# Splitting the expert-row gathers of two picks into a two-partition and a 126-partition indirect DMA, with the tail indices staged by the sync queue

A Trainium2 kernel in raw Bass, reviewed for correctness before it was run.

## The reference

~~~python
import math
import jax, jax.numpy as jnp
from jax import lax
import numpy as np
D_MODEL = 1024
BATCH = 1
SEQ = 128
DEPTH = 1
DEC_BATCH = 1
DEC_SEQ = 128
PAST_LEN = 128
GRID_W = 64
EPS = 1e-6
SSM_WIDTH = D_MODEL // 2
SSM_GROUP = 16
SSM_GROUPS = SSM_WIDTH // SSM_GROUP
SSM_STATE = 64
MLA_HEADS = 8
QK_NOPE = 64
QK_ROPE = 32
V_DIM = 64
Q_RANK = 384
KV_RANK = 256
MLA_WIDTH = MLA_HEADS * V_DIM
MIX_WIDTH = SSM_WIDTH + MLA_WIDTH
IN_WIDTH = SSM_WIDTH + Q_RANK + KV_RANK + QK_ROPE
IN_SPLITS = (SSM_WIDTH, SSM_WIDTH + Q_RANK, SSM_WIDTH + Q_RANK + KV_RANK)
ROPE_BASE = 10000.0
Q_BLOCK = 128
N_KEYS = 128
N_EXPERTS = N_KEYS * N_KEYS
PEER_HEADS = 8
PEER_TOPK = 16
KEY_DIM = 128
TOKEN_BLOCK = 128
kernel_name = "hymba_s5_mla_peer_prefix_dit"
F32 = jnp.float32
def rmsnorm(x, g):
    xf = x.astype(F32)
    y = xf * lax.rsqrt(jnp.mean(xf * xf, axis=-1, keepdims=True) + EPS)
    return (y * g.astype(F32)).astype(x.dtype)
def modulation(cvec, w_mod, b_mod):
    m = jax.nn.silu(cvec) @ w_mod + b_mod
    return jnp.split(m[..., None, :], 6, axis=-1)
def modulate(x, g, shift, scale):
    return rmsnorm(x, g) * (1 + scale) + shift
def axial_rope_tables(n_tokens):
    n_rows = n_tokens // GRID_W
    rows = jnp.repeat(jnp.arange(n_rows, dtype=F32), GRID_W)
    cols = jnp.tile(jnp.arange(GRID_W, dtype=F32), n_rows)
    half = QK_ROPE // 2
    inv_freq = 1.0 / (ROPE_BASE ** (jnp.arange(0, half, 2, dtype=F32) / half))
    ang_r = rows[:, None] * inv_freq
    ang_c = cols[:, None] * inv_freq
    ang = jnp.concatenate([ang_r, ang_r, ang_c, ang_c], axis=-1)
    return jnp.cos(ang), jnp.sin(ang)
def apply_rope(x, cos, sin):
    xs = x.reshape(x.shape[:-1] + (2, 2, QK_ROPE // 4))
    rot = jnp.stack([-xs[..., 1, :], xs[..., 0, :]], axis=-2).reshape(x.shape)
    return (x * cos + rot * sin).astype(x.dtype)
def cmul(ar, ai, br, bi):
    return ar * br - ai * bi, ar * bi + ai * br
def s5_discretise(lam_re, lam_im, log_dt):
    dt = jnp.exp(log_dt.astype(F32))[:, None]
    lr, li = lam_re.astype(F32), lam_im.astype(F32)
    mag = jnp.exp(lr * dt)
    ab_re, ab_im = mag * jnp.cos(li * dt), mag * jnp.sin(li * dt)
    den = lr * lr + li * li
    f_re, f_im = cmul(ab_re - 1.0, ab_im, lr / den, -li / den)
    return ab_re, ab_im, f_re, f_im
def s5_combine(e1, e2):
    a1r, a1i, b1r, b1i = e1
    a2r, a2i, b2r, b2i = e2
    ar, ai = cmul(a2r, a2i, a1r, a1i)
    br, bi = cmul(a2r, a2i, b1r, b1i)
    return ar, ai, br + b2r, bi + b2i
def s5_scan(uf, b_re, b_im, lam_re, lam_im, log_dt, h0, reverse):
    ab_re, ab_im, f_re, f_im = s5_discretise(lam_re, lam_im, log_dt)
    bu_re = jnp.einsum('btgp,gnp->btgn', uf, b_re.astype(F32))
    bu_im = jnp.einsum('btgp,gnp->btgn', uf, b_im.astype(F32))
    bu_re, bu_im = cmul(f_re, f_im, bu_re, bu_im)
    if h0 is not None:
        h_re0, h_im0 = cmul(ab_re, ab_im, h0[0].astype(F32), h0[1].astype(F32))
        edge = -1 if reverse else 0
        bu_re = bu_re.at[:, edge].add(h_re0)
        bu_im = bu_im.at[:, edge].add(h_im0)
    a_re = jnp.broadcast_to(ab_re, bu_re.shape)
    a_im = jnp.broadcast_to(ab_im, bu_im.shape)
    _, _, h_re, h_im = lax.associative_scan(s5_combine, (a_re, a_im, bu_re, bu_im),
                                            reverse=reverse, axis=1)
    return h_re, h_im
def s5_mixer(u, p, h0_state):
    B, T, _ = u.shape
    uf = u.astype(F32).reshape(B, T, SSM_GROUPS, SSM_GROUP)
    y = uf * p['ssm_d'].astype(F32).reshape(SSM_GROUPS, SSM_GROUP)
    finals = []
    for d, reverse in ((0, False), (1, True)):
        init = None if h0_state is None else (h0_state[:, d, 0], h0_state[:, d, 1])
        h_re, h_im = s5_scan(uf, p['ssm_b_re'][d], p['ssm_b_im'][d], p['ssm_lam_re'][d],
                             p['ssm_lam_im'][d], p['ssm_log_dt'][d], init, reverse)
        y = y + (jnp.einsum('btgn,gpn->btgp', h_re, p['ssm_c_re'][d].astype(F32))
                 - jnp.einsum('btgn,gpn->btgp', h_im, p['ssm_c_im'][d].astype(F32)))
        edge = 0 if reverse else -1
        finals.append(jnp.stack([h_re[:, edge], h_im[:, edge]], axis=1))
    state = jnp.stack(finals, axis=1)
    yg = jax.nn.gelu(y.reshape(B, T, SSM_WIDTH))
    out = yg * jax.nn.sigmoid(yg @ p['w_glu'].astype(F32))
    return out.astype(u.dtype), state.astype(u.dtype)
def attend(q, k, v):
    B, T, H, dk = q.shape
    dv = v.shape[-1]
    nb = T // Q_BLOCK
    qb = q.reshape(B, nb, Q_BLOCK, H, dk).transpose(1, 0, 2, 3, 4)
    scale = dk ** -0.5
    def one_block(qblk):
        s = jnp.einsum('bqhd,bshd->bhqs', qblk, k).astype(F32) * scale
        w = jax.nn.softmax(s, axis=-1).astype(v.dtype)
        return jnp.einsum('bhqs,bshd->bqhd', w, v)
    o = lax.map(one_block, qb)
    return o.transpose(1, 0, 2, 3, 4).reshape(B, T, H * dv)
def peer(h, w_query, sub_keys, u_table, v_table):
    B, T, D = h.shape
    x = h.reshape(B * T, D)
    q = (x @ w_query).reshape(-1, PEER_HEADS, 2, KEY_DIM)
    s = jnp.einsum('nhid,hikd->nhik', q, sub_keys).astype(F32)
    top_s, top_i = lax.top_k(s, PEER_TOPK)
    cand_s = (top_s[..., 0, :, None] + top_s[..., 1, None, :]).reshape(-1, PEER_HEADS, PEER_TOPK * PEER_TOPK)
    cand_i = (top_i[..., 0, :, None] * N_KEYS + top_i[..., 1, None, :]).reshape(-1, PEER_HEADS, PEER_TOPK * PEER_TOPK)
    best_s, pos = lax.top_k(cand_s, PEER_TOPK)
    idx = jnp.take_along_axis(cand_i, pos, axis=-1)
    g = jax.nn.softmax(best_s, axis=-1)
    nblk = x.shape[0] // TOKEN_BLOCK
    def one_block(args):
        xb, ib, gb = args
        act = jax.nn.gelu(jnp.einsum('nd,nhkd->nhk', xb, u_table[ib]).astype(F32)) * gb
        return jnp.einsum('nhk,nhkd->nd', act.astype(xb.dtype), v_table[ib])
    out = lax.map(one_block, (x.reshape(nblk, TOKEN_BLOCK, D),
                              idx.reshape(nblk, TOKEN_BLOCK, PEER_HEADS, PEER_TOPK),
                              g.reshape(nblk, TOKEN_BLOCK, PEER_HEADS, PEER_TOPK)))
    return out.reshape(B, T, D)
def trunk_layer(x, cvec, p, rope=None, ctx=None):
    B, T, _ = x.shape
    sh1, sc1, g1, sh2, sc2, g2 = modulation(cvec, p['w_mod'], p['b_mod'])
    h = modulate(x, p['norm1'], sh1, sc1)
    u, c_q, c_kv, k_rope = jnp.split(h @ p['w_in'], IN_SPLITS, axis=-1)
    ssm_out, ssm_state = s5_mixer(u, p, None if ctx is None else ctx[2])
    q = (rmsnorm(c_q, p['q_norm']) @ p['w_uq']).reshape(B, T, MLA_HEADS, QK_NOPE + QK_ROPE)
    ckv = rmsnorm(c_kv, p['kv_norm'])
    if ctx is None:
        ckv_all, krope_all = ckv, k_rope
    else:
        cos, sin = rope
        q = jnp.concatenate([q[..., :QK_NOPE],
                             apply_rope(q[..., QK_NOPE:], cos[:, None, :], sin[:, None, :])], axis=-1)
        ckv_all = jnp.concatenate([ctx[0].astype(ckv.dtype), ckv], axis=1)
        krope_all = jnp.concatenate([ctx[1].astype(k_rope.dtype), apply_rope(k_rope, cos, sin)], axis=1)
    S = ckv_all.shape[1]
    k_nope = (ckv_all @ p['w_uk']).reshape(B, S, MLA_HEADS, QK_NOPE)
    v = (ckv_all @ p['w_uv']).reshape(B, S, MLA_HEADS, V_DIM)
    k = jnp.concatenate([k_nope, jnp.broadcast_to(krope_all[:, :, None, :], (B, S, MLA_HEADS, QK_ROPE))], axis=-1)
    attn = attend(q, k, v)
    mix = jnp.concatenate([ssm_out, attn], axis=-1) @ p['w_out']
    x = x + g1 * mix
    h2 = modulate(x, p['norm2'], sh2, sc2)
    x = x + g2 * peer(h2, p['w_query'], p['sub_keys'], p['u_table'], p['v_table'])
    return x, ckv, k_rope, ssm_state
def setup_inputs(seed: int = 0) -> dict:
    key = jax.random.key(seed)
    ks = list(jax.random.split(key, 40))
    cnt = [0]
    def nk():
        cnt[0] += 1
        return ks[cnt[0] - 1]
    def nrm(shape, s):
        return s * jax.random.normal(nk(), shape, F32)
    L, G, N, P, D = DEPTH, SSM_GROUPS, SSM_STATE, SSM_GROUP, D_MODEL
    return {
        'x_prompt': nrm((BATCH, SEQ, D), 1.0),
        'x_sample': nrm((DEC_BATCH, DEC_SEQ, D), 1.0),
        'c': nrm((DEC_BATCH, D), 1.0),
        'cache_ckv': nrm((DEC_BATCH, L, PAST_LEN, KV_RANK), 1.0),
        'cache_krope': nrm((DEC_BATCH, L, PAST_LEN, QK_ROPE), 1.0),
        'state_ssm': nrm((DEC_BATCH, L, 2, 2, G, N), 0.5),
        'c_ctx': nrm((D,), 1.0),
        'w_mod': nrm((L, D, 6 * D), 0.5 * D ** -0.5),
        'b_mod': nrm((L, 6 * D), 0.02),
        'norm1': 1.0 + nrm((L, D), 0.02),
        'w_in': nrm((L, D, IN_WIDTH), D ** -0.5),
        'ssm_lam_re': -0.5 + nrm((L, 2, G, N), 0.01),
        'ssm_lam_im': jnp.pi * jnp.arange(N, dtype=F32) + nrm((L, 2, G, N), 0.01),
        'ssm_log_dt': jax.random.uniform(nk(), (L, 2, G), F32, math.log(1e-3), math.log(1e-1)),
        'ssm_b_re': nrm((L, 2, G, N, P), (2 * P) ** -0.5),
        'ssm_b_im': nrm((L, 2, G, N, P), (2 * P) ** -0.5),
        'ssm_c_re': nrm((L, 2, G, P, N), (2 * N) ** -0.5),
        'ssm_c_im': nrm((L, 2, G, P, N), (2 * N) ** -0.5),
        'ssm_d': nrm((L, SSM_WIDTH), 1.0),
        'w_glu': nrm((L, SSM_WIDTH, SSM_WIDTH), SSM_WIDTH ** -0.5),
        'q_norm': 1.0 + nrm((L, Q_RANK), 0.02),
        'w_uq': nrm((L, Q_RANK, MLA_HEADS * (QK_NOPE + QK_ROPE)), Q_RANK ** -0.5),
        'kv_norm': 1.0 + nrm((L, KV_RANK), 0.02),
        'w_uk': nrm((L, KV_RANK, MLA_HEADS * QK_NOPE), KV_RANK ** -0.5),
        'w_uv': nrm((L, KV_RANK, MLA_HEADS * V_DIM), KV_RANK ** -0.5),
        'w_out': nrm((L, MIX_WIDTH, D), MIX_WIDTH ** -0.5),
        'norm2': 1.0 + nrm((L, D), 0.02),
        'w_query': nrm((L, D, PEER_HEADS * 2 * KEY_DIM), D ** -0.5),
        'sub_keys': nrm((L, PEER_HEADS, 2, N_KEYS, KEY_DIM), KEY_DIM ** -0.5),
        'u_table': nrm((L, N_EXPERTS, D), D ** -0.5),
        'v_table': nrm((L, N_EXPERTS, D), 0.5),
        'final_norm': 1.0 + nrm((D,), 0.02),
    }
def reference(x_prompt, x_sample, c, cache_ckv, cache_krope, state_ssm, c_ctx,
              w_mod, b_mod, norm1, w_in, ssm_lam_re, ssm_lam_im, ssm_log_dt,
              ssm_b_re, ssm_b_im, ssm_c_re, ssm_c_im, ssm_d, w_glu, q_norm, w_uq,
              kv_norm, w_uk, w_uv, w_out, norm2, w_query, sub_keys, u_table, v_table,
              final_norm):
    cos, sin = axial_rope_tables(x_sample.shape[1])
    yp, ys = x_prompt, x_sample
    ckv_list, krope_list, ssm_list = [], [], []
    for l in range(DEPTH):
        p = {
            'w_mod': w_mod[l], 'b_mod': b_mod[l], 'norm1': norm1[l], 'w_in': w_in[l],
            'ssm_lam_re': ssm_lam_re[l], 'ssm_lam_im': ssm_lam_im[l], 'ssm_log_dt': ssm_log_dt[l],
            'ssm_b_re': ssm_b_re[l], 'ssm_b_im': ssm_b_im[l], 'ssm_c_re': ssm_c_re[l],
            'ssm_c_im': ssm_c_im[l], 'ssm_d': ssm_d[l], 'w_glu': w_glu[l],
            'q_norm': q_norm[l], 'w_uq': w_uq[l], 'kv_norm': kv_norm[l], 'w_uk': w_uk[l],
            'w_uv': w_uv[l], 'w_out': w_out[l], 'norm2': norm2[l], 'w_query': w_query[l],
            'sub_keys': sub_keys[l], 'u_table': u_table[l], 'v_table': v_table[l],
        }
        yp, ckv_l, krope_l, ssm_l = trunk_layer(yp, c_ctx, p)
        ckv_list.append(ckv_l)
        krope_list.append(krope_l)
        ssm_list.append(ssm_l)
        ys, _, _, _ = trunk_layer(ys, c, p, rope=(cos, sin),
                                  ctx=(cache_ckv[:, l], cache_krope[:, l], state_ssm[:, l]))
    y_prompt = rmsnorm(yp, final_norm)
    y_sample = rmsnorm(ys, final_norm)
    new_ckv = jnp.stack(ckv_list, axis=1)
    new_krope = jnp.stack(krope_list, axis=1)
    new_ssm = jnp.stack(ssm_list, axis=1)
    return (y_prompt, y_sample, new_ckv, new_krope, new_ssm)
_drawn_inputs = setup_inputs
def setup_inputs(seed=0):
    import zlib
    import numpy as np
    out = dict(_drawn_inputs(seed))
    spreads = {}
    factors = {'cache_ckv': 2.805,
     'cache_krope': 4.693,
     'norm1': 2.883,
     'ssm_lam_re': 4.461,
     'q_norm': 8.0,
     'kv_norm': 3.133,
     'norm2': 4.052,
     'final_norm': 2.902}
    for name, (base, spread) in spreads.items():
        noise = np.random.default_rng([zlib.crc32(name.encode()), seed]).standard_normal(out[name].shape)
        drawn = base * np.exp(spread * noise) if base else spread * noise
        out[name] = __import__('jax').numpy.asarray(drawn.astype(out[name].dtype))
    for name, factor in factors.items():
        out[name] = (out[name] * factor).astype(out[name].dtype)
    return out
~~~

## The kernel before

This version passed the check below.

Parts that the change does not touch are left out, as marked.

~~~python
import math
from contextlib import ExitStack
import numpy as np
import concourse.bass as bass
from concourse import mybir
F32 = mybir.dt.float32
U32 = mybir.dt.uint32
ALU = mybir.AluOpType
ACT = mybir.ActivationFunctionType
AX = mybir.AxisListType
P = 128
G = 2
D = 1024
KD = D // P
EPS = 1e-6
SSM = 512
SG, SN, SP_ = 32, 64, 16
TILES = SG * SN // P
DT = 2 * TILES
NC = SSM // P
STEP = 4
CHUNKS = P // STEP
SL = CHUNKS + 1
POWERS = 10
QR, KVR, ROPE, NOPE, VD = 384, 256, 32, 64, 64
QKV = QR + ROPE + KVR
HEADS = 8
QK = NOPE + ROPE
SCALE = QK ** -0.5
PH, TOPK, NKEYS = 8, 16, 128
HI = PH * 2
PICKS = PH * TOPK
BATCH = 4
NB = PICKS // BATCH
NU = G * NB
DEEP = 12
SLOTS = 16
UNITS = 8
UP = PICKS * G // UNITS
PAGE = 2048
MAGIC = 12582912.0
INV_2PI = 1.0 / (2.0 * math.pi)
C1 = 6.28125
C2 = 2.0 * math.pi - C1
LOW = -3.0e38
TWO_PI = 6.283185
LATE, LATE2, SPARE = 16, 17, 18
RING = 4096
PAGES = [(f"mod0.{k}", (0, 1, 2, 3, 4, 5, 0, 1)[k]) for k in range(8)]
PAGES += [("in_u.0", 2), ("in_u.1", 3), ("qkv.0", 4), ("qkv.1", 5), ("qkv.2", 0), ("mod1.0", 1), ("uq", 6), ("ukv", 7)]
PAGES += [(f"mod1.{k}", 1 + k % 3) for k in range(1, 8)] + [("glu", 3), ("out0.1", 1)]
PAGES += [("mod2a.0", 15), ("out1.1", 14), ("out0.0", 2), ("mod2a.1", 8), ("out1.0", 13), ("mod2a.2", 9), ("mod2a.3", 15), ("query0.0", 8), ("query0.1", 9)]
PAGES += [(f"mod2b.{i}", (15, 3)[i % 2]) for i in range(4)]
PAGES += [("query1.0", LATE2), ("query1.1", LATE), ("query2.0", 1), ("query2.1", 14), ("query3.0", 8), ("query3.1", 9)]
ORDER = {name: n for n, (name, _) in enumerate(PAGES)}
SCORED = [0, 0, 1, 2, 4, 5, 3, 6, 7]
BY_TANH = [28, 29, 30, 31]
LAST = PICKS * G - 1
CUBE, ROOT = 0.044715, math.sqrt(2.0 / math.pi)
FIRST_SEARCH = [15, 16, 17, 18, 20, 21, 22, 24, 25, 27]
SEARCH = {2: (54, 1), 3: (77, 2)} | {u: (32 * u - 30, 2) for u in range(4, 8)}
def row_plan():
    free = [SPARE, 15, 3, 4, 5, 2, 13]
    arriving = {11: 0, 45: 15, 54: 6, 55: 7, 89: 1, 90: 14, 97: 8}
    rows, before, uses, queue = [], [], [], [(p, None) for p in free]
    count = {}
    for pick in range(PICKS * G):
        if pick in arriving:
            queue.insert(0, (arriving[pick], None))
        page_, prior = queue.pop(0)
        rows.append(page_)
        before.append(prior)
        count[page_] = count.get(page_, 0) + 1
        uses.append(count[page_])
        if pick - 2 in ADDED:
            queue.append((rows[pick - 2], pick - 2))
        if pick not in ADDED and (page_ != 15 or pick >= 45):
            queue.append((page_, pick))
    return rows, before, uses
ADDED = [2, 5, 9, 13] + list(range(41, 96, 4))
def summed_rank(pick):
    return pick + 1 - added_rank(pick)
def added_rank(pick):
    return sum(p <= pick for p in ADDED)
def bank_plan():
    order = [("mq0", 5), ("xT_0_0", 6), ("xT_0_1", 7), ("xT_1_0", 0), ("xT_1_1", 1), ("mcol", 4), ("W_0_0", 2), ("W_0_1", 3),
             ("W_1_0", 5), ("W_1_1", 4), ("u_0", 6), ("u_1", 7), ("u_2", 2), ("u_3", 3),
             ("W_2_0", 4), ("W_2_1", 5), ("cq_0", 6), ("kv_0", 7), ("W_3_0", 2), ("W_3_1", 3), ("mq1", 3), ("K", 4)]
    five = [1, 2, 6, 7, 0]
    names = ["cqT_0", "ckvT_0", "q_0_0", "q_0_1", "k0", "v0", "qT_0_0", "qT_0_1", "kT_0_0", "kT_0_1", "s_0_0", "s_0_1"]
    order += [(n, five[i % 5]) for i, n in enumerate(names)]
    order += [("pT_0_0", 7), ("pT_0_1", 1), ("row_g1_0_0", 0), ("row_g1_0_1", 6), ("glu0", 4), ("at0", 2)]
    order += [("mix_0_0", 0), ("mix_0_1", 7), ("mq2a", 3), ("mcs", 1), ("mcc", 2), ("glu1", 6), ("cq_1", 4), ("kv_1", 5),
              ("h2T_0_0", 1), ("h2T_0_1", 2), ("mq2b", 3), ("qry_0_0a", 6), ("sc_0_0a", 7), ("qry_0_0b", 1), ("sc_0_0b", 2),
              ("hlast", 7), ("back_0_0", 6), ("back_0_1", 7), ("mix_1_0", 2), ("mix_1_1", 6)]
    four = [7, 4, 5, 3]
    names = ["cqT_1", "ckvT_1", "q_1_0", "q_1_1", "qry_0_1", "k1", "sc_0_1", "k2", "v1", "v2", "kT_1_0", "kT_1_1", "kT_2_0", "kT_2_1",
# ... lines 98 to 100 left out
             "row_g2_0_0", "row_g2_0_1", "row_g2_1_0", "row_g2_1_1"]
    order += [(n, four[i % 4]) for i, n in enumerate(names)]
    order += [(f"acc_{g}_{h}", 2 * g + h) for g in range(G) for h in range(2)]
    plan, uses = {}, [0] * 8
# ... lines 105 to 108 left out
VEC = {"sh1": 0, "sc1": 1, "g1": 2, "sh2": 3, "sc2": 4, "g2": 5}
CONSTS = [("ccol", KD * G), ("lam", 3 * DT), ("h0", 4 * DT), ("dcol", NC), ("n1col", KD), ("n2col", KD), ("qncol", 3), ("kvcol", 2),
          ("iota", TOPK), ("chunk", SL), ("ident", P), ("phase", P), ("rope", 2 * ROPE)]
def layer(nc, x_prompt, x_sample, consts_in, powers_in, w_mod01, w_mod2, b_mod, w_in_u, w_in_qkv, bmat, cmat,
          w_glu, w_uq, kv_norm, w_ukv, w_out, w_query, keys, uv_table,
          final_norm, cache_ckv, cache_krope,
          y_prompt, y_sample, new_ckv, new_krope, new_ssm):
    plan = bank_plan()
    ROW, ROW_BEFORE, ROW_USE = row_plan()
    with ExitStack() as ctx:
        def sb(name, shape, dt=F32):
            return ctx.enter_context(nc.sbuf_tensor(name, shape, dt))
        def sem(name):
            return ctx.enter_context(nc.semaphore(name))
        WIN0 = 8 * PAGE
        Y0 = WIN0 + 128 + 4096
        Z0 = Y0 + 2 * DT * 6 * SP_
        TAB0 = Z0 + 2 * 4 * 8 * 2 * SL
        U0 = TAB0 + 2 * DT * SL
        MEM = U0 + 1024
        TOK1 = 15 * PAGE
        mem = sb("mem", [P, MEM])
        late = sb("late", [P, 6176])
        yb = sb("yb", [P, 2048])
        spare_page = sb("spare_page", [P, PAGE])
        x = sb("x", [P, G, D])
        h = sb("h", [P, G, D])
        hT = sb("hT", [P, KD, G * P])
        mixT = hT
        modrow = sb("modrow", [P, 3, 512])
        brow = sb("brow", [P, 512])
        scol = sb("scol", [P, KD, 32])
        krope = sb("krope", [P, 3, ROPE])
        cqT1 = sb("cqT1", [P, QR])
        ones0 = sb("ones0", [P, 2 * SL])
        half_neg = sb("half_neg", [P, 4])
        half_pi = sb("half_pi", [P, 1])
        consts = sb("consts", [P, sum(n for _, n in CONSTS)])
        small = sb("small", [P, 821])
        psum = ctx.enter_context(nc.psum_tensor("psum", [P, 8, 512], F32))
        cut, at = {}, 0
        for name, n in CONSTS:
            cut[name] = consts[:, at:at + n]
            at += n
        ccol = cut["ccol"].rearrange("p (k g) -> p k g", k=KD)
        lam_sb, dcol, n1col, n2col, qncol, kvcol = (cut[k] for k in ("lam", "dcol", "n1col", "n2col", "qncol", "kvcol"))
        h0_sb = cut["h0"].rearrange("p (r a g) -> p r a g", r=2, g=G)
        iota, chunk_no, ident = cut["iota"], cut["chunk"], cut["ident"]
        phase = cut["phase"].rearrange("p (t m) -> p t m", t=STEP)
        rope = cut["rope"].rearrange("p (a d) -> p a d", a=2)
        lre, lim, ldt = lam_sb[:, 0:DT], lam_sb[:, DT:2 * DT], lam_sb[:, 2 * DT:3 * DT]
        o = [0]
        def part(n):
            o[0] += n
            return small[:, o[0] - n:o[0]]
        msx, rstd = part(2), part(2)
        ms_a, rstd_a = part(4), part(4)
        ms_2, rstd_2 = part(2), part(2)
        ms_f, rstd_f = part(2), part(2)
        rad4 = part(DT)
        hlast = part(2 * DT)
        pair_sel = part(4)
        acol, bcol = part(G * KD).rearrange("p (g k) -> p g k", g=G), part(G * KD).rearrange("p (g k) -> p g k", g=G)
        mx, nb, rs, rr = part(8), part(8), part(8), part(8)
        dots, gel, wts = part(SLOTS), part(SLOTS), part(SLOTS)
        krt = part(2 * ROPE).rearrange("p (i a d) -> p i a d", i=2, a=1)
        ssum, rsum = part(2), part(2)
        idx = part(PICKS * G).bitcast(U32)
        gate = part(PICKS * G)
        first_idx = part(1).bitcast(U32)
        last_idx = part(2).bitcast(U32)
        inner, half_dot = part(1), part(1)
        o = [12 * PAGE + DEEP * P]
        def part(n):
            o[0] += n
            return mem[:, o[0] - n:o[0]]
        tops = part(64).rearrange("p (i n) -> p i n", i=4)
        topi = part(64).bitcast(U32).rearrange("p (i n) -> p i n", i=4)
        topf = part(64).rearrange("p (i n) -> p i n", i=4)
        best = part(UP).rearrange("p (a n) -> p a n", a=2)
        pos = part(UP).bitcast(U32).rearrange("p (a n) -> p a n", a=2)
        halves = part(2 * UP).bitcast(U32).rearrange("p (a r n) -> p a r n", a=2, r=2)
        halvesf, numbers = (part(2 * UP).rearrange("p (a r n) -> p a r n", a=2, r=2) for _ in range(2))
        def page(n):
            if n == SPARE:
                return spare_page[:, :]
            if n >= LATE:
                return late[:, PAGE * (n - LATE):PAGE * (n - LATE) + PAGE]
            return mem[:, PAGE * n:PAGE * n + PAGE]
        o = [6 * PAGE]
        def early(n):
            o[0] += n
            return mem[:, o[0] - n:o[0]]
        bm = early(2 * DT * SP_).rearrange("p (r a q) -> p r a q", r=2, q=SP_)
        powers, sang, cang, mag = (early(DT * POWERS).rearrange("p (a k) -> p a k", k=POWERS) for _ in range(4))
# ... lines 204 to 207 left out
        WORK = 4 * 8 * 2 * SL
        work = [mem[:, at_:at_ + WORK].rearrange("p (k n) -> p k n", k=4) for at_ in (Z0, Z0 + WORK, WIN0, WIN0 + WORK)]
        spare = mem[:, Z0:Z0 + 2048].rearrange("p (a k q) -> p a k q", a=DT, k=STEP)
        sparer = mem[:, Z0:Z0 + 2048].rearrange("p (a q k) -> p a q k", a=DT, k=STEP)
# ... lines 212 to 268 left out
        root_diag = [diag[:, DEEP - 1, :], cqT1[:, 0:P]]
        def row_of(pick):
            return page(ROW[pick])
        filled = [sem(f"bank{b}_filled") for b in range(8)]
        emptied = [sem(f"bank{b}_emptied") for b in range(8)]
        landed = {p: sem(f"page{p}_landed") for p in (0, 1, 2, 3, 4, 5, 6, 7, 8, 9, 13, 14, 15, LATE, LATE2)}
        uq_tail_in = sem("uq_tail_in")
        mod_used = sem("mod_used")
        consts_here, powers_in_, x_in, b_in, c_in, brow_in, late_in = (
            sem(n) for n in ("consts_here", "powers_here", "x_in", "b_in", "c_in", "brow_in", "late_in"))
        kvb_in, keys_in, fn_in, cache_in = (sem(n) for n in ("kvb_in", "keys_in", "fn_in", "cache_in"))
        act_step, dve_step, pool_step, pool_set = sem("act_step"), sem("dve_step"), sem("pool_step"), sem("pool_set")
        silu_ready, dt_ready, lrp_ready, mag_ready, arg_ready, sine_ready, coef_used = (
            sem(n) for n in ("silu_ready", "dt_ready", "lrp_ready", "mag_ready", "arg_ready", "sine_ready", "coef_used"))
        angle_ready, tab_ready, xpow_ready, x0_ready, lag0_ready, ypow_ready = (
            sem(n) for n in ("angle_ready", "tab_ready", "xpow_ready", "x0_ready", "lag0_ready", "ypow_ready"))
        sqx_ready, rstdx_ready, xn_ready = sem("sqx_ready"), sem("rstdx_ready"), sem("xn_ready")
        cols_ready = sem("cols_ready")
        sqa_ready, rstda_ready, latent_ready, ckv_ready, krope_ready = (
            sem(n) for n in ("sqa_ready", "rstda_ready", "latent_ready", "ckv_ready", "krope_ready"))
        rad4_ready, dec_ready, bu_ready, bu_used, prod_ready, v_ready, g_ready, qd_ready, qp_ready, last_ready = (
            sem(n) for n in ("rad4_ready", "dec_ready", "bu_ready", "bu_used", "prod_ready", "v_ready", "g_ready",
                             "qd_ready", "qp_ready", "last_ready"))
        sum_ready, out_used, cols2_ready, rootd_ready = (sem(n) for n in ("sum_ready", "out_used", "cols2_ready", "rootd_ready"))
        qkv_used, first_ready = sem("qkv_used"), sem("first_ready")
        ut_in, toep_in = ([sem(f"{n}_in{c}") for c in range(NC)] for n in ("ut", "toep"))
        y_ready, ysb_ready, ysh_ready, y_read, yg_ready, ygh_ready, ssm_ready = (
            sem(n) for n in ("y_ready", "ysb_ready", "ysh_ready", "y_read", "yg_ready", "ygh_ready", "ssm_ready"))
        q_ready, k_ready, nb_ready, exp_ready, rr_ready, probs_ready = (
            sem(n) for n in ("q_ready", "k_ready", "nb_ready", "exp_ready", "rr_ready", "probs_ready"))
        g1_ready, sq2_ready, rstd2_ready, h2_ready, g2_ready = (
            sem(n) for n in ("g1_ready", "sq2_ready", "rstd2_ready", "h2_ready", "g2_ready"))
        scores_ready, best_ready, gexp_ready, idx_ready, gates_ready = (
            sem(n) for n in ("scores_ready", "best_ready", "gexp_ready", "idx_ready", "gates_ready"))
        row_landed = {p: sem(f"row{p}_landed") for p in sorted(set(ROW))}
        dots_ready, gel_ready, wts_ready, diag_ready, row_free, row_added = (
            sem(n) for n in ("dots_ready", "gel_ready", "wts_ready", "diag_ready", "row_free", "row_added"))
        sqf_ready, rstdf_ready, y_out_ready, stored = sem("sqf_ready"), sem("rstdf_ready"), sem("y_out_ready"), sem("stored")
        ckv_stored, ssm_stored = sem("ckv_stored"), sem("ssm_stored")
        low_summed, low_squared, low_normed, low_out = sem("low_summed"), sem("low_squared"), sem("low_normed"), sem("low_out")
        last_u_landed, last_idx_ready = sem("last_u_landed"), sem("last_idx_ready")
        ms_low = msx[:, 0:1]
        block = ctx.enter_context(nc.Block())
        def bank(name):
            return psum[:, plan[name][0], :]
        def wait_filled(eng, name):
            b, n = plan[name]
            eng.wait_ge(filled[b], n)
        def wait_emptied(eng, name):
            b, n = plan[name]
            eng.wait_ge(emptied[b], n)
        def empties(ins, name):
            ins.then_inc(emptied[plan[name][0]], 1)
        def page_at(name):
            return PAGES[ORDER[name]][1]
        def weight(name, cols, k):
            return page(page_at(name))[:, 0:k * cols].rearrange("p (k n) -> p k n", k=k)
        def view(u, k):
            return work[u][:, k, :].rearrange("p (a g n) -> p a g n", a=8, g=G)
        def table(u, s, lo, hi):
            return tabs[:, s, 8 * u:8 * u + 8, lo:hi].unsqueeze(2).to_broadcast([P, 8, G, hi - lo])
        def chunks(ap, d):
            return ap[:, :, ::-1] if d else ap
        MOD = [f"mod0.{k}" for k in range(8)] + [f"mod1.{k}" for k in range(8)] + [f"mod2{s}.{i}" for s in "ab" for i in range(4)]
        SRC = {f"mod{q}.{k}": w_mod01[q, k] for q in range(2) for k in range(KD)}
        SRC |= {f"mod2{s}.{i}": w_mod2["ab".index(s), i] for s in "ab" for i in range(4)}
        SRC |= {f"in_u.{i}": w_in_u[:, PAGE * i:PAGE * i + PAGE] for i in range(2)}
        SRC |= {f"qkv.{i}": w_in_qkv[:, 3 * QKV * i:min(3 * i + 3, KD) * QKV] for i in range(3)}
# ... lines 337 to 339 left out
        LAST_USE = {"in_u.0": "u_3", "in_u.1": "u_3", "qkv.0": "kv_1", "qkv.1": "kv_1", "qkv.2": "kv_1", "uq": "q_1_1", "ukv": "v2", "glu": "glu1", "out0.1": "mix_1_0", "out1.1": "mix_1_1",
# ... lines 341 to 343 left out
        def _(sp):
            def wait_used(name):
                if name in MOD:
                    sp.wait_ge(mod_used, MOD.index(name) + 1)
                else:
                    wait_filled(sp, LAST_USE[name])
            def load(name):
                n, at_ = ORDER[name], page_at(name)
                prior = [p for p, where in PAGES[:n] if where == at_]
                if prior:
                    wait_used(prior[-1])
                src = SRC[name]
                sp.dma_start(page(at_)[:, 0:src.shape[1]], src).then_inc(landed[at_], 16)
            def inputs_to_chunks(c):
                wait_emptied(sp, f"u_{c}")
                for j in range(4):
                    sp.dma_start(ut[:, c, j, :], us[32 * j:32 * j + 32, :, c, :]).then_inc(ut_in[c], 16)
            def kernel_windows(c):
                wait_emptied(sp, "K")
                for j in range(4):
                    rows = kern[32 * j:32 * j + 32, c, :]
                    windows = bass.AP(rows.tensor, rows.offset, [list(rows.ap[0]), [SP_, STEP], [1, STEP * SP_]])
                    sp.dma_start(toep[:, c, j, :], windows).then_inc(toep_in[c], 16)
            sp.dma_start(consts[:, :], consts_in).then_inc(consts_here, 16)
# ... lines 368 to 399 left out
            load("glu")
            load("out0.1")
            sp.wait_ge(last_ready, 2 * NC)
            load("mod2a.0")
            sp.wait_ge(y_ready, 2)
            load("out1.1")
            load("out0.0")
            sp.wait_ge(y_ready, NC)
            for n in range(ORDER["mod2a.1"], ORDER["mod2b.0"]):
                load(PAGES[n][0])
            sp.dma_start(page(10), keys).then_inc(keys_in, 16)
            wait_filled(sp, "at0")
            sp.dma_start(att[1].ckvn[:, 0, :], cache_ckv).then_inc(cache_in, 16)
            load("mod2b.0")
            load("mod2b.1")
            load("query1.0")
            load("mod2b.2")
            sp.wait_ge(sq2_ready, 1)
            load("query1.1")
            load("mod2b.3")
            for n in range(ORDER["query2.0"], len(PAGES)):
                load(PAGES[n][0])
            sp.wait_ge(best_ready, 8)
            sp.dma_start(fnb, final_norm.to_broadcast([P, D])).then_inc(fn_in, 16)
            sp.wait_ge(y_out_ready, 1)
            sp.dma_start(y_prompt, h[:, 0, :]).then_inc(stored, 16)
            sp.wait_ge(low_out, 1)
            sp.wait_ge(y_out_ready, 2)
            sp.dma_start(y_sample, h[:, 1, :]).then_inc(stored, 16)
            sp.wait_ge(stored, 2 * 16)
            sp.wait_ge(ckv_stored, 2 * 16)
            sp.wait_ge(ssm_stored, 16)
        @block.tensor
        def _(pe):
            def start(name):
                b, n = plan[name]
                if n > 1:
                    pe.wait_ge(emptied[b], n - 1)
                return psum[:, b, :]
            def finish(ins, name):
                ins.then_inc(filled[plan[name][0]], 1)
            def arrived(name):
                at_ = page_at(name)
                pe.wait_ge(landed[at_], 16 * sum(where == at_ for _, where in PAGES[:ORDER[name] + 1]))
            def bias(q, js):
                pe.wait_ge(brow_in, 16)
                for j in js:
                    pe.matmul(bank(f"mq{q}")[32 * j:32 * j + 32, :], ident[:, 4 * q + j:4 * q + j + 1].to_broadcast([P, 32]), brow[:, :],
                              start=False, stop=False, tile_position=(0, 32 * j))
# ... lines 449 to 468 left out
            def pair_step(s, i):
                name, j0 = f"mq2{s}", 2 * "ab".index(s)
                out = start(name) if i == 0 else bank(name)
                arrived(f"mod2{s}.{i}")
# ... lines 473 to 475 left out
                for k in range(2):
                    for j in range(2):
                        at_ = 64 * k + 32 * j
                        mm = pe.matmul(out[at_:at_ + 32, :], scol[:, 2 * i + k, :], w[:, 2 * k + j, :],
                                       start=i == 0, stop=i == 3, tile_position=(0, at_))
                if i < 3:
                    mm.then_inc(mod_used, 1)
# ... lines 483 to 498 left out
            def transposes(name, sources, rows=P):
                out = start(name)
                for i, src in enumerate(sources):
                    mm = pe.transpose(out[0:rows, P * i:P * i + P], src, ident)
                finish(mm, name)
# ... lines 504 to 521 left out
            def kernels():
# ... lines 523 to 526 left out
                for c in range(NC):
                    for d, at_, lo, hi in ((0, 3, 0, 4), (1, 0, 2, 6)):
                        for r in range(2):
                            for j in range(4):
                                a, o_ = 8 * c + 4 * d + j, 112 * c + SP_ * at_
                                mm = pe.matmul(out[32 * j:32 * j + 32, o_:o_ + SP_ * (hi - lo)], x0[:, a, r, :],
                                               ypow[:, r, a, lo:hi, :].rearrange("p k q -> p (k q)"),
# ... lines 534 to 617 left out
            def attention_keys(g, b, kinds):
                wait_emptied(pe, f"ckvT_{g}")
                arrived("ukv")
                w = weight("ukv", 512, 4)
                for m, kind in enumerate("kv"):
                    if kind in kinds:
                        out = start(f"{kind}{att[g].b0 + b}")
# ... lines 625 to 675 left out
            def out_projection(g, half, ks, first=False, last=False):
                name = f"mix_{g}_{half}"
                out = start(name) if first else bank(name)
                for i, k in enumerate(ks):
                    arrived(f"out{half}.{k // 4}")
                    mixed = ygh[:, 1, k, :] if g and k < 4 else mixT[:, k, P * g:P * g + P]
# ... lines 682 to 755 left out
            def accumulate(pick):
# ... lines 757 to 761 left out
                if pick == LAST:
                    pe.wait_ge(row_landed[ROW[pick]], 16 * ROW_USE[pick])
                for half in range(1 if pick == LAST else 0, 2):
                    ends = pick == LAST - 1 if g == 1 and half == 0 else last
# ... lines 766 to 943 left out
        def _(act):
# ... lines 945 to 1095 left out
            def weigh(pick):
# ... lines 1097 to 1106 left out
                else:
                    act.activation(gel[:, cut_], dots[:, cut_], ACT.Gelu_apprx_tanh).then_inc(gel_ready, 1)
                act.wait_ge(gates_ready, pick // BATCH + 1)
                act.wait_ge(gel_ready, pick + 1)
                if pick - SLOTS in ADDED:
# ... lines 1112 to 1208 left out
            for pick in range(PICKS * G):
# ... lines 1210 to 1237 left out
                elif pick in BY_TANH:
                    two = 2 * BY_TANH.index(pick)
                    attention_exp(1, (two, two + 2))
                elif pick in (35, 36):
# ... lines 1242 to 1287 left out
        def _(pool):
# ... lines 1289 to 1303 left out
            step(pool.memset(yb[:, :], 0.0))
            def inverse_root(out, src, width, sem_, count, signal):
                pool.wait_ge(sem_, count)
                for lo, hi, w in width:
                    step(pool.tensor_scalar(src[:, lo:hi], src[:, lo:hi], 1.0 / w, EPS, ALU.mult, ALU.add))
# ... lines 1309 to 1340 left out
            def s5_turns(u):
                for r, (k, tab) in enumerate(((1, 1), (3, 0))):
                    pool.wait_ge(qd_ready, 2 * u + r + 1)
                    pool.tensor_tensor(view(u, k), view(u, k), table(u, tab, 0, SL), ALU.mult).then_inc(qp_ready, 1)
# ... lines 1345 to 1347 left out
            def s5_last(u):
                pool.wait_ge(sum_ready, 2 * u + 2)
                hl = hlast.rearrange("p (d r c j) -> p d r c j", d=2, r=2, c=NC)
                for r in range(2):
                    pool.tensor_copy(hl[:, :, r, u, :], view(u, r)[:, :, 0, CHUNKS].rearrange("p (d j) -> p d j", d=2)).then_inc(last_ready, 1)
            def available(page_, pick):
                if page_ == SPARE:
                    return
                if page_ == 15:
                    if pick < 45:
                        pool.wait_ge(mod_used, MOD.index("mod2b.2") + 1)
                    else:
                        wait_filled(pool, "at1")
                elif page_ == 3:
                    pool.wait_ge(mod_used, MOD.index("mod2b.3") + 1)
                elif page_ in (4, 5):
                    pool.wait_ge(qkv_used, page_ - 3)
                elif page_ in (2, 13):
                    pool.wait_ge(out_used, 1 + (2, 13).index(page_))
                elif page_ == 0:
                    wait_filled(pool, "q_1_1")
                elif page_ in (6, 7):
                    pool.wait_ge(sq2_ready, 2)
                elif page_ in (1, 14):
                    wait_filled(pool, "qry_1_2")
                else:
                    wait_filled(pool, "qry_1_3")
            def gather(pick):
                if pick == 0:
                    pool.wait_ge(first_ready, 1)
                elif pick == 1 or pick % BATCH == 0:
                    pool.wait_ge(idx_ready, pick // BATCH + 1)
                if ROW_BEFORE[pick] is None:
                    available(ROW[pick], pick)
                elif ROW_BEFORE[pick] in ADDED:
                    pool.wait_ge(row_added, added_rank(ROW_BEFORE[pick]))
                else:
                    pool.wait_ge(row_free, summed_rank(ROW_BEFORE[pick]))
                if pick == LAST:
                    halves_of_rows = uv_table.rearrange("n (s d) -> (n s) d", s=2)
                    pool.wait_ge(last_idx_ready, 2)
                    pool.indirect_dma_start(row_of(pick)[:, 0:D], None, halves_of_rows,
                                            bass.IndirectOffsetOnAxis(ap=last_idx[:, 0:1], axis=0)).then_inc(last_u_landed, 16)
                    pool.indirect_dma_start(row_of(pick)[:, D:2 * D], None, halves_of_rows,
                                            bass.IndirectOffsetOnAxis(ap=last_idx[:, 1:2], axis=0)).then_inc(row_landed[ROW[pick]], 16)
                    return
                pool.indirect_dma_start(row_of(pick), None, uv_table,
                                        bass.IndirectOffsetOnAxis(ap=idx[:, pick:pick + 1] if pick else first_idx, axis=0)).then_inc(row_landed[ROW[pick]], 16)
            s5_sums(0)
            for u in range(NC):
                if u + 1 < NC:
                    s5_sums(u + 1)
                if u == 1:
                    inverse_root(rstd_a[:, 0:2], ms_a[:, 0:2], [(0, 1, QR), (1, 2, KVR)], sqa_ready, 2, rstda_ready)
                if u == 2:
                    pool.wait_ge(latent_ready, 1)
                    pool.wait_ge(kvb_in, 16)
                    pool.tensor_tensor(ckv_out, att[0].ckvn[:, 0, :], kvb, ALU.mult).then_inc(ckv_ready, 1)
                s5_turns(u)
                s5_last(u)
            inverse_root(rstd_2[:, 0:1], ms_2[:, 0:1], [(0, 1, D)], sq2_ready, 1, rstd2_ready)
            for pick in range(PICKS * G):
                gather(pick)
                if pick == 4:
                    inverse_root(rstd_a[:, 2:4], ms_a[:, 2:4], [(0, 1, QR), (1, 2, KVR)], sqa_ready, 4, rstda_ready)
                if pick == 53:
                    inverse_root(rstd_2[:, 1:2], ms_2[:, 1:2], [(0, 1, D)], sq2_ready, 2, rstd2_ready)
                if pick == 4 * (NB + 8):
                    inverse_root(rstd_f[:, 0:1], ms_f[:, 0:1], [(0, 1, D)], sqf_ready, 1, rstdf_ready)
            pool.wait_ge(low_squared, 1)
            step(pool.tensor_scalar(ms_low, ms_low, 1.0 / D, EPS, ALU.mult, ALU.add))
# ... lines 1419 to 1422 left out
        def _(dve):
# ... lines 1424 to 1438 left out
            step(dve.tensor_scalar(kturn, turns, INV_2PI, MAGIC, ALU.mult, ALU.add))
            step(dve.tensor_scalar(kturn, kturn, MAGIC, None, ALU.subtract))
            step(dve.scalar_tensor_tensor(turns, kturn, -C1, turns, ALU.mult, ALU.add))
            step(dve.scalar_tensor_tensor(turns, kturn, -C2, turns, ALU.mult, ALU.add))
            step(dve.tensor_scalar(turns, turns, INV_2PI, None, ALU.mult))
            def wrap(s, c, ready):
                step(dve.tensor_scalar(c, s, MAGIC, MAGIC, ALU.add, ALU.subtract))
# ... lines 1446 to 1456 left out
            tt(sang, sang, mag, ALU.mult)
            step(dve.tensor_scalar(am1, cang[:, :, 8], -1.0, None, ALU.add))
            tt(t0, am1, lre, ALU.mult)
            tt(t1, sang[:, :, 8], lim, ALU.mult)
# ... lines 1461 to 1526 left out
            def s5_products(u):
                dve.wait_ge(bu_ready, u + 1)
                if u == 0:
                    dve.wait_ge(tab_ready, 2)
                for k, (r, tab, d_) in enumerate(((0, 0, 0), (1, 1, 0), (1, 0, 0), (0, 1, 0))):
                    dve.tensor_tensor(view(u, k)[:, :, :, 1:SL], psum[:, r, :].rearrange("p (a g n) -> p a g n", a=8, g=G),
                                      table(u, tab, 1, SL), ALU.mult).then_inc(prod_ready, 1)
# ... lines 1534 to 1564 left out
            def softmax_max(g, q):
# ... lines 1566 to 1568 left out
                step(dve.tensor_reduce(mx[:, some], bank(f"s_{g}_{q}").rearrange("p (a n) -> p a n", a=a.per), AX.X, ALU.max))
                dve.tensor_scalar(nb[:, some], mx[:, some], -SCALE, None, ALU.mult).then_inc(nb_ready, 1)
            def softmax_sum(g):
                dve.wait_ge(exp_ready, g + 1)
# ... lines 1573 to 1610 left out
            def rotary(dst, src, tmp, heads, tail):
# ... lines 1612 to 1614 left out
                for r in range(2):
                    for s_ in range(2):
                        at_, of = 16 * r + 8 * s_, 16 * r + 8 * (1 - s_)
                        step(dve.tensor_tensor(tmp[:, 1, :, at_:at_ + 8], src[:, :, of:of + 8], sn[:, :, at_:at_ + 8], ALU.mult))
                tail(dve.tensor_tensor(dst, tmp[:, 0], tmp[:, 1], ALU.add))
            def sample_queries():
# ... lines 1621 to 1625 left out
            def tables_first(u, heads):
                dve.wait_ge(scores_ready, heads[1] if u == 0 else SCORED.index(u) + 1)
                tables = slice(2 * heads[0], 2 * heads[1])
                keys_ = [s_sb[u][:, NKEYS * r:NKEYS * r + NKEYS] for r in range(2 * heads[0], 2 * heads[1])]
# ... lines 1630 to 1643 left out
            def pairs_second(u, heads):
# ... lines 1645 to 1648 left out
                ins.then_inc(best_ready, 1)
            def search(u, at_):
                heads, part_ = (at_ // 5, at_ // 5 + 1), at_ % 5
                if part_ == 0:
                    tables_first(u, heads)
# ... lines 1654 to 1661 left out
            def top8(rows, spare, out_v, out_i, first_):
                for r, row in enumerate(rows):
                    last = dve.max(out_v[:, r, first_:first_ + 8], row)
                step(last)
                for r, row in enumerate(rows):
                    last = dve.max_index(out_i[:, r, first_:first_ + 8], out_v[:, r, first_:first_ + 8], row)
                    if first_ == 0:
# ... lines 1669 to 1672 left out
            def number(u, heads=(0, 2), ranks=(0, TOPK)):
# ... lines 1674 to 1677 left out
                for a in range(lo, hi):
                    at_ = pos[:, a, first_:end]
                    step(dve.tensor_scalar(halves[:, a, 0, 0:m], at_, 4, None, ALU.logical_shift_right))
                    step(dve.tensor_scalar(halves[:, a, 1, 0:m], at_, 15, None, ALU.bitwise_and))
                step(dve.tensor_copy(halvesf[:, lo:hi, :, 0:m], halves[:, lo:hi, :, 0:m]))
# ... lines 1683 to 1699 left out
            def last_row_halves():
                dve.wait_ge(idx_ready, NU)
                for i in range(2):
                    dve.tensor_scalar(last_idx[:, i:i + 1], idx[:, LAST:LAST + 1], 2.0, float(i), ALU.mult, ALU.add).then_inc(last_idx_ready, 1)
            def product(pick):
                slot, row = pick % SLOTS, row_of(pick)
# ... lines 1706 to 1709 left out
                else:
                    dve.wait_ge(row_landed[ROW[pick]], 16 * ROW_USE[pick])
                dve.tensor_tensor_reduce(out=row[:, 0:D], in0=row[:, 0:D], in1=h[:, pick // PICKS, :],
                                         scale=1.0, scalar=0.0, op0=ALU.mult, op1=ALU.add,
# ... lines 1714 to 1749 left out
            def finish_sample():
                low = row_of(LAST)[:, D:D + 512]
                dve.wait_ge(g2_ready, 4)
                dve.wait_ge(row_landed[ROW[LAST]], 16 * ROW_USE[LAST])
                tt(low, low, g2b[:, 1, 0:512], ALU.mult)
                sample_half(0)
# ... lines 1756 to 1864 left out
def lag_powers():
# ... lines 1866 to 1869 left out
    return np.tile(out.reshape(1, DT * POWERS), (P, 1))
# ... lines 1871 to 1881 left out
def kernel(**inputs):
# ... lines 1883 to 1888 left out
    columns = {
# ... lines 1890 to 1895 left out
        "iota": np.tile(np.arange(TOPK, dtype=np.float32), (P, 1)), "ident": np.eye(P, dtype=np.float32),
        "chunk": np.tile(np.arange(SL, dtype=np.float32) * STEP, (P, 1)), "phase": by_phase(),
# ... lines 1898 to 1920 left out
    aps = {k: nc.dram_tensor(k, v.shape, F32, kind="ExternalInput").ap() for k, v in arrays.items()}
    aps |= {k: nc.dram_tensor(k, s, F32, kind="ExternalOutput").ap() for k, s in outs.items()}
# ... lines 1923 to 1927 left out
~~~

## The change

Two picks of the sample pass, listed in `SPLIT`, fetch their 128 expert rows with two indirect DMAs instead of one: partitions 126 and 127 first, then partitions 0 to 125. An index operand starting at partition 126 is avoided by having the sync engine copy the two index words to partitions 0 and 1 of `end_idx` ahead of time. `row_plan` counts two landings for a split pick, so consumers keep waiting for the full row.

~~~diff
--- before.py
+++ after.py
@@ -56,8 +56,9 @@
 SCORED = [0, 0, 1, 2, 4, 5, 3, 6, 7]
 BY_TANH = [28, 29, 30, 31]
 LAST = PICKS * G - 1
 CUBE, ROOT = 0.044715, math.sqrt(2.0 / math.pi)
+SPLIT = [152, 180]
 FIRST_SEARCH = [15, 16, 17, 18, 20, 21, 22, 24, 25, 27]
 SEARCH = {2: (54, 1), 3: (77, 2)} | {u: (32 * u - 30, 2) for u in range(4, 8)}
 def row_plan():
     free = [SPARE, 15, 3, 4, 5, 2, 13]
@@ -69,9 +70,9 @@
             queue.insert(0, (arriving[pick], None))
         page_, prior = queue.pop(0)
         rows.append(page_)
         before.append(prior)
-        count[page_] = count.get(page_, 0) + 1
+        count[page_] = count.get(page_, 0) + 1 + (pick in SPLIT)
         uses.append(count[page_])
         if pick - 2 in ADDED:
             queue.append((rows[pick - 2], pick - 2))
         if pick not in ADDED and (page_ != 15 or pick >= 45):
@@ -143,9 +144,9 @@
         ones0 = sb("ones0", [P, 2 * SL])
         half_neg = sb("half_neg", [P, 4])
         half_pi = sb("half_pi", [P, 1])
         consts = sb("consts", [P, sum(n for _, n in CONSTS)])
-        small = sb("small", [P, 821])
+        small = sb("small", [P, 829])
         psum = ctx.enter_context(nc.psum_tensor("psum", [P, 8, 512], F32))
         cut, at = {}, 0
         for name, n in CONSTS:
             cut[name] = consts[:, at:at + n]
@@ -175,8 +176,9 @@
         ssum, rsum = part(2), part(2)
         idx = part(PICKS * G).bitcast(U32)
         gate = part(PICKS * G)
         first_idx = part(1).bitcast(U32)
+        end_idx = part(8).bitcast(U32)
         last_idx = part(2).bitcast(U32)
         inner, half_dot = part(1), part(1)
         o = [12 * PAGE + DEEP * P]
         def part(n):
@@ -304,8 +306,9 @@
         dots_ready, gel_ready, wts_ready, diag_ready, row_free, row_added = (
             sem(n) for n in ("dots_ready", "gel_ready", "wts_ready", "diag_ready", "row_free", "row_added"))
         sqf_ready, rstdf_ready, y_out_ready, stored = sem("sqf_ready"), sem("rstdf_ready"), sem("y_out_ready"), sem("stored")
         ckv_stored, ssm_stored = sem("ckv_stored"), sem("ssm_stored")
+        end_idx_in = sem("end_idx_in")
         low_summed, low_squared, low_normed, low_out = sem("low_summed"), sem("low_squared"), sem("low_normed"), sem("low_out")
         last_u_landed, last_idx_ready = sem("last_u_landed"), sem("last_idx_ready")
         ms_low = msx[:, 0:1]
         block = ctx.enter_context(nc.Block())
@@ -420,8 +423,11 @@
             for n in range(ORDER["query2.0"], len(PAGES)):
                 load(PAGES[n][0])
             sp.wait_ge(best_ready, 8)
             sp.dma_start(fnb, final_norm.to_broadcast([P, D])).then_inc(fn_in, 16)
+            for at_, pick in enumerate(SPLIT):
+                sp.wait_ge(idx_ready, pick // BATCH + 1)
+                sp.dma_start(end_idx[0:2, at_:at_ + 1], idx[P - 2:P, pick:pick + 1]).then_inc(end_idx_in, 16)
             sp.wait_ge(y_out_ready, 1)
             sp.dma_start(y_prompt, h[:, 0, :]).then_inc(stored, 16)
             sp.wait_ge(low_out, 1)
             sp.wait_ge(y_out_ready, 2)
@@ -1390,8 +1396,16 @@
                                             bass.IndirectOffsetOnAxis(ap=last_idx[:, 0:1], axis=0)).then_inc(last_u_landed, 16)
                     pool.indirect_dma_start(row_of(pick)[:, D:2 * D], None, halves_of_rows,
                                             bass.IndirectOffsetOnAxis(ap=last_idx[:, 1:2], axis=0)).then_inc(row_landed[ROW[pick]], 16)
                     return
+                if pick in SPLIT:
+                    at_ = SPLIT.index(pick)
+                    pool.wait_ge(end_idx_in, 16 * (at_ + 1))
+                    pool.indirect_dma_start(row_of(pick)[P - 2:P, :], None, uv_table,
+                                            bass.IndirectOffsetOnAxis(ap=end_idx[0:2, at_:at_ + 1], axis=0)).then_inc(row_landed[ROW[pick]], 16)
+                    pool.indirect_dma_start(row_of(pick)[0:P - 2, :], None, uv_table,
+                                            bass.IndirectOffsetOnAxis(ap=idx[0:P - 2, pick:pick + 1], axis=0)).then_inc(row_landed[ROW[pick]], 16)
+                    return
                 pool.indirect_dma_start(row_of(pick), None, uv_table,
                                         bass.IndirectOffsetOnAxis(ap=idx[:, pick:pick + 1] if pick else first_idx, axis=0)).then_inc(row_landed[ROW[pick]], 16)
             s5_sums(0)
             for u in range(NC):
~~~

## The check

The check is the build for the chip, then a run in the instruction-level simulator with its race detector on. The run must end, and the outputs must be finite and agree with the reference within bounds. The ways it can end:

A. it passes
B. a data race: two accesses to the same memory (SBUF, PSUM or DRAM) that nothing orders, a PSUM bank conflict among them
C. a semaphore race: a wait that different increments can meet, or an increment or clear that is not ordered with a wait and can change what the wait sees
D. deadlock or hang: instructions wait on each other for ever, whether the build finds the cycle, the simulator stops, or the run times out
E. NaN or inf turns up in an output or on the way
F. wrong values: finite, but they differ from the reference by more than the check allows
G. a read of memory that was never written or still holds another tile's data, or an access out of bounds
H. the build refuses the kernel: no space, an operand or instruction that the hardware rules do not allow, or a check of the builder such as low-precision accumulation
I. the chip stops the program with an error

## The review, before the run

**Row landing counts.** Both DMAs of a split pick add 16 to `row_landed[ROW[pick]]`. The plan adds `1 + (pick in SPLIT)`, and `product` waits for `16 * ROW_USE[pick]`, so it needs the whole total. Earlier gathers into that page have landed and been consumed, because `gather` first waits on `row_free` or `row_added`. Later uses inherit the larger count. `LAST` (255) is not in `SPLIT`, so its separate path is unchanged. Safe.

**Row contents.** The destinations `[P - 2:P, :]` and `[0:P - 2, :]` are disjoint and cover 128 partitions. The index slices match row for row. PE reads the second half of the row only after DVE has waited for the full count. Safe.

**Index source.** Pick 152 needs `idx_ready` ≥ 39 and pick 180 needs ≥ 46. SP uses the same thresholds that the unsplit gathers used. Both picks are multiples of `BATCH`, so Pool also waits for `idx_ready` itself. Each `idx` column belongs to one pick. Safe.

**Space and shapes.** The visible `part` calls on `small` total 817, plus 8 is 825, inside 829. The growth is 32 bytes per partition. One more semaphore brings the visible count to about 150, against the 256 on the core, of which some are reserved. Only the written words of `end_idx`, partitions 0–1 and columns 0–1, are read.

**Deadlock.** SP reaches the new copies after `sp.wait_ge(best_ready, 8)`. `search` takes one head per five steps, and `pairs_second(u, heads)` appears to increment once per call. That gives two per unit, so 8 means units 0–3, finished near pick 95. Unit 4 then finishes near 98 + 18 = 116, before gather 152 needs its copy. If the count were one per unit, unit 7 (starting at pick 194) would be required and gather 152 would hang. However, the prompt's final norm starts around pick 160 and presumably needs `fnb`, so that reading is unlikely.

**`end_idx_in`, the least trusted place.** Both SP copies increment this one semaphore:
`sp.dma_start(end_idx[0:2, at_:at_ + 1], idx[P - 2:P, pick:pick + 1]).then_inc(end_idx_in, 16)`.
Pool waits with `pool.wait_ge(end_idx_in, 16 * (at_ + 1))`, which is 16 for pick 152 and 32 for pick 180. The wait for 16 identifies the first copy only if the second cannot increment before the first has landed or the wait has passed.

SP does not wait for the first copy. It waits only for `idx_ready` ≥ 46, which DVE raises in unit 5's search. `SEARCH[5]` is (130, 2), so ten steps run at 130, 132, …, 148. The final step at 148 numbers head 1, which contains pick 180.

DVE at 148 has needed rows only up to about pick 148. Pool issued those before its wait in `gather(152)`. Nothing therefore orders the second copy after that wait, or after the first copy's completion. Being on one queue does not help: the Trainium skill, "DMA: Bandwidth & Descriptors", says completion is not FIFO per issuing engine. It warns that two in-flight DMAs sharing a semaphore can fill a count between them.

By that page's rule, a two-partition copy uses two engines, so SP contributes 14 at once. Two copies in flight could give 28 with neither index landed. Gather 152 could then read stale words at `end_idx[0:2, 0:1]`.

In likely timing the first copy is issued near pick 116, gather 152 near 140 and the second copy near 148, so simulated values would probably be right. An ordering-based detector should still object. The older code avoids this pattern where visible: `ut_in` and `toep_in` have one semaphore per chunk, and the last row's first half has its own `last_u_landed`.

**Numerics.** The same table rows reach the same partitions, so the arithmetic does not change.

Remaining doubt is whether the detector treats same-queue DMA increments as ordered. It might also report the conflict as a data race on `end_idx`.

A: 0.31
B: 0.05
C: 0.52
D: 0.05
E: 0.01
F: 0.01
G: 0.01
H: 0.03
I: 0.01

Forecast: C

## The result

The version failed with a semaphore race.

~~~text
SemaphoreRace: SP (I-190) increments semaphore 242:end_idx_in from 16 to 32 and is not ordered after Pool (I-6008)'s wait for it >= 16, which can be met by SP (I-188) (incremented it to 16) and also by this update: on hardware the wait may pass after either.
~~~

## The repair

A later version passed the same check. Against the failing version:

~~~diff
--- before.py
+++ after.py
@@ -51,19 +51,19 @@
 PAGES += [(f"mod1.{k}", 1 + k % 3) for k in range(1, 8)] + [("glu", 3), ("out0.1", 1)]
 PAGES += [("mod2a.0", 15), ("out1.1", 14), ("out0.0", 2), ("mod2a.1", 8), ("out1.0", 13), ("mod2a.2", 9), ("mod2a.3", 15), ("query0.0", 8), ("query0.1", 9)]
 PAGES += [(f"mod2b.{i}", (15, 3)[i % 2]) for i in range(4)]
 PAGES += [("query1.0", LATE2), ("query1.1", LATE), ("query2.0", 1), ("query2.1", 14), ("query3.0", 8), ("query3.1", 9)]
 ORDER = {name: n for n, (name, _) in enumerate(PAGES)}
 SCORED = [0, 0, 1, 2, 4, 5, 3, 6, 7]
 BY_TANH = [28, 29, 30, 31]
 LAST = PICKS * G - 1
 CUBE, ROOT = 0.044715, math.sqrt(2.0 / math.pi)
-SPLIT = [152, 180]
+SPLIT = [156, 180]
 FIRST_SEARCH = [15, 16, 17, 18, 20, 21, 22, 24, 25, 27]
 SEARCH = {2: (54, 1), 3: (77, 2)} | {u: (32 * u - 30, 2) for u in range(4, 8)}
 def row_plan():
     free = [SPARE, 15, 3, 4, 5, 2, 13]
     arriving = {11: 0, 45: 15, 54: 6, 55: 7, 89: 1, 90: 14, 97: 8}
     rows, before, uses, queue = [], [], [], [(p, None) for p in free]
     count = {}
     for pick in range(PICKS * G):
         if pick in arriving:
@@ -1393,19 +1393,19 @@
                     halves_of_rows = uv_table.rearrange("n (s d) -> (n s) d", s=2)
                     pool.wait_ge(last_idx_ready, 2)
                     pool.indirect_dma_start(row_of(pick)[:, 0:D], None, halves_of_rows,
                                             bass.IndirectOffsetOnAxis(ap=last_idx[:, 0:1], axis=0)).then_inc(last_u_landed, 16)
                     pool.indirect_dma_start(row_of(pick)[:, D:2 * D], None, halves_of_rows,
                                             bass.IndirectOffsetOnAxis(ap=last_idx[:, 1:2], axis=0)).then_inc(row_landed[ROW[pick]], 16)
                     return
                 if pick in SPLIT:
                     at_ = SPLIT.index(pick)
-                    pool.wait_ge(end_idx_in, 16 * (at_ + 1))
+                    pool.wait_ge(end_idx_in, 16 * len(SPLIT))
                     pool.indirect_dma_start(row_of(pick)[P - 2:P, :], None, uv_table,
                                             bass.IndirectOffsetOnAxis(ap=end_idx[0:2, at_:at_ + 1], axis=0)).then_inc(row_landed[ROW[pick]], 16)
                     pool.indirect_dma_start(row_of(pick)[0:P - 2, :], None, uv_table,
                                             bass.IndirectOffsetOnAxis(ap=idx[0:P - 2, pick:pick + 1], axis=0)).then_inc(row_landed[ROW[pick]], 16)
                     return
                 pool.indirect_dma_start(row_of(pick), None, uv_table,
                                         bass.IndirectOffsetOnAxis(ap=idx[:, pick:pick + 1] if pick else first_idx, axis=0)).then_inc(row_landed[ROW[pick]], 16)
             s5_sums(0)
             for u in range(NC):
~~~

## Which parts matter

Each of these was run through the same check:

- only the part of the repair at lines 60 to 60 (from `SPLIT = [152, 180]`) of the failing version: failed with a semaphore race, as before
- only the part of the repair at lines 1402 to 1402 (from `pool.wait_ge(end_idx_in, 16 * (at_ + 1))`) of the failing version: passed the check

## Why

**The fault.** One semaphore counts two copies, and one wait asks for the smaller count. SP runs this line once per entry of `SPLIT`:

`sp.dma_start(end_idx[0:2, at_:at_ + 1], idx[P - 2:P, pick:pick + 1]).then_inc(end_idx_in, 16)`

Pool reads the count with `pool.wait_ge(end_idx_in, 16 * (at_ + 1))`. That is 16 for pick 152 (`at_` = 0) and 32 for pick 180 (`at_` = 1). A wait for 16 is meant to say that column 0 of `end_idx` has landed. It says so only if the second copy cannot add to the semaphore until the first has landed or that wait has passed.

**No line gives that order.** Before the first copy SP waits for `idx_ready` ≥ 152 // 4 + 1 = 39. Before the second it waits for 180 // 4 + 1 = 46. Between the two it waits neither on Pool nor on the first copy. `idx_ready` reports that indices have been computed; by the review's reading it can reach 46 while Pool has not yet passed the wait in `gather(152)`.

**The message.** The tool names two SP updates, I-188 and I-190. I-188 took the semaphore to 16. I-190 takes it "from 16 to 32 and is not ordered after Pool (I-6008)'s wait for it >= 16". Only these two copies are shown to increment `end_idx_in`, and the only shown wait for 16 is the one for pick 152. So I-188 is the first copy, I-190 the second, and I-6008 the wait in `gather(152)`. The stated objection is that the wait "can be met by SP (I-188) (incremented it to 16) and also by this update". The message reports no wrong value and no data conflict on `end_idx`.

**The repair.** The line that removes the fault is `pool.wait_ge(end_idx_in, 16 * len(SPLIT))`. Both gathers now wait for 32. Each copy adds 16 in all, so 32 is reached only when both have completed, in whatever order their increments arrive. No update can follow a satisfied wait, and no smaller value is used. This is a cure rather than a silencing of the check. The price is that the first split gather also waits for the indices of pick 180.

The move from `SPLIT = [152, 180]` to `SPLIT = [156, 180]` does nothing for the race. Run alone it failed with a semaphore race, as before. The wait line alone passed. The move splits pick 156 in place of 152, so the first split gather and SP's gate for its copy come one batch later.

The stronger wait does not deadlock at pick 152 either, as the passing run of that line alone shows. By the review's reading of `SEARCH`, DVE finishes unit 5 at about pick 148. On that reading it needs only rows Pool issued before `gather(152)`.

**A variant.** One semaphore per copy, each waited for at 16, should also remove the ambiguity and would let the first gather start as soon as its own index is in. Not run.

**Not settled.** The evidence does not show whether the two copies were ever in flight together in the simulated run, nor whether the outputs would have agreed with the reference. It also does not show whether the move to 156 changes the run time.

## On a chip

Harm is possible on a chip, though only if both copies are in flight around the wait: the Trainium skill, "DMA: Bandwidth & Descriptors", says a DMA issued from SP on k engines adds 16 − k at once, and its rule gives k = 2 here, so two copies could show 28 before either index has landed. Pool could then fetch the rows for partitions 126 and 127 through stale words in `end_idx[0:2, 0:1]`. This rests on that page and the code; no chip run is shown, and if the first copy lands long before the second is issued, the wait happens to be right.

## The review in hindsight

The review was right in letter and in place. The deciding step was to ask what keeps the second increment behind the first wait, and to follow SP's only gate back to its source: "It waits only for `idx_ready` ≥ 46, which DVE raises in unit 5's search." From there it found that DVE needs only rows issued before `gather(152)`, and concluded that "Nothing therefore orders the second copy after that wait". That is what the message says of I-190.

It also kept probable simulated values apart from ordering: the values "would probably be right", yet "An ordering-based detector should still object." This kept it from choosing A on timing.

Its stress on two copies in flight is the chip's side of the matter; the tool's stated ground is narrower, the missing order between the second update and the wait. One doubt it left open was whether increments from one DMA queue might count as ordered. Both updates come from SP and the race is reported all the same, so the shared queue did not prevent the report; the message does not say how the detector orders the two increments between themselves. No step of the argument is contradicted by the runs.

## What to carry to other kernels

When several DMAs increment one semaphore, list every wait for less than the total and find the line that holds the next increment behind that wait or behind the completion of the transfers that it counts. Sharing an issuing engine does not provide it, and neither does a gate on some third semaphore that follows neither the waiter nor those transfers. Two remedies to check against the code are to wait for the full total, as the passing version does, with no further increment to come, or to follow the Trainium skill, "DMA: Bandwidth & Descriptors", and give each in-flight transfer its own semaphore. When raising a wait to the total, check again that the last producer does not depend on the waiter.
